# A change to a kernel

A Trainium2 kernel in raw Bass. Each change is traced through the code before it is run; then its result is given, and at the end why.

## The inputs

From the reference program:

~~~python
D_MODEL = 1024
BATCH = 1
SEQ = 512
DEPTH = 1
HEAD_DIM = 64
BLOCK = 128
RMS_EPS = 1e-6
SUBLN_EPS = 1e-5
A_HEADS = 4
A_QK = A_HEADS * 2 * HEAD_DIM
A_WIDTH = A_HEADS * 2 * HEAD_DIM
B_HEADS = 8
B_KV_HEADS = 2
B_GROUP = B_HEADS // B_KV_HEADS
B_WIDTH = B_HEADS * HEAD_DIM
B_KV = B_KV_HEADS * HEAD_DIM
WINDOW = 128
C_HEADS = 8
C_WIDTH = C_HEADS * HEAD_DIM
N_BRANCH = 3
SPLITS = (A_QK, A_QK, A_WIDTH, A_WIDTH,
          B_WIDTH, B_KV, B_KV, B_WIDTH,
          C_WIDTH, C_WIDTH, C_WIDTH, C_HEADS, C_WIDTH,
          N_BRANCH * D_MODEL)
D_IN = sum(SPLITS)
D_MIX = D_MODEL
RG_WIDTH = 3 * D_MIX // 8
HG_WIDTH = 3 * D_MIX // 8
SC_WIDTH = D_MIX - RG_WIDTH - HG_WIDTH
RG_HEADS = RG_WIDTH // HEAD_DIM
HG_HEADS = HG_WIDTH // HEAD_DIM
RG_CONV = 4
SC_CONV = 3
FFN_CONV = 3
RG_C = 8.0
HG_CHUNK = 64
D_FF = 2816
PLE_DIM = 256
EPS = 1e-6
N_PROJ = sum(PROJ_SIZES)
PROJ_SPLITS = [int(s) for s in np.cumsum(PROJ_SIZES)[:-1]]
_drawn_inputs = setup_inputs
def setup_inputs(seed=0):
    out = dict(first_inputs(seed))
    for name, value in second_inputs(seed + 1).items():
        if name != "x":
            out[name + "_2"] = value
    return out
def setup_inputs(seed=0):
    import zlib
    import numpy as np
    out = dict(_drawn_inputs(seed))
    spreads = {}
    factors = {'b_forget': 4.293,
     'lambda_k1': 5.141,
     'lambda_q2': 5.392,
     'subln_gain': 3.149,
     'sinks': 5.693,
     'rg_b_r_2': 23.66,
     'rg_b_i_2': 8.0,
     'mix_out_gain_2': 4.162,
     'norm_ffn_gain_2': 4.993,
     'final_norm_gain_2': 8.078}
    for name, (base, spread) in spreads.items():
        noise = np.random.default_rng([zlib.crc32(name.encode()), seed]).standard_normal(out[name].shape)
        drawn = base * np.exp(spread * noise) if base else spread * noise
        out[name] = __import__('jax').numpy.asarray(drawn.astype(out[name].dtype))
    for name, factor in factors.items():
        out[name] = (out[name] * factor).astype(out[name].dtype)
    return out
~~~

## The kernel

This version passes the check below. Parts that the changes do not touch are left out, as marked.

~~~python
import math
from contextlib import ExitStack
import numpy as np
import concourse.bass as bass
from concourse import mybir
F32 = mybir.dt.float32
F32R = mybir.dt.float32r
U8 = mybir.dt.uint8
ALU = mybir.AluOpType
ACT = mybir.ActivationFunctionType
P = 128
T = 512
H = T // 2
KD = 8
BLK = 4
# ... lines 16 to 21 left out
WK = [3, 4, 5, 6, 7, 0, 1, 2]
NFIRST = 5
NPAIR = 22
NR, NS, LOOK = 5, 6, 5
WARM = 8
# ... lines 27 to 32 stand in the diff
LAM_INIT = 0.8 - 0.6 * math.exp(-0.3 * 0)
# ... lines 34 to 40 left out
    at = 0
# ... lines 42 to 48 left out
NVEC = _vec_table()
# ... lines 50 to 63 stand in the diff
    tm("win", KC, 4)
# ... lines 65 to 83 left out
    for c in (GA, GB):
        for t in range(4):
            fm("win", c + P * t)
    for i, (d, n) in enumerate(TURN):
# ... lines 88 to 95 stand in the diff
    units.append([("wo", 7, P * d, P) for d in range(2)])
# ... lines 97 to 108 left out
    for d in range(NFIRST, 8):
        units.append([("wout", k, P * d, P) for k in WK])
# ... lines 111 to 119 stand in the diff
        fm("ple_g", P * d)
    return [u[i:i + n] for u in units for n in [len(u) if u[-1][3] < P else BLK] for i in range(0, len(u), n)]
# ... lines 122 to 126 left out
class Plan:
    def __init__(self):
        self.steps = []
# ... lines 130 to 136 stand in the diff
                self.load_of[p, x] = n
                if x == "A12":
# ... lines 139 to 147 left out
        for n, _ in self.units:
            self.last_load.append(max([-1 if n is None else n, *self.last_load[-1:]]))
        self.bank, self.before, self.holder, self.turn = {}, {}, {}, {}
# ... lines 151 to 155 left out
    def add(self, *step):
        self.steps.append(step)
    def take(self, ring, tile):
        banks = {"main": (0, 1, 2, 3), "first2": (0, 1), "last2": (2, 3), "ups": (0, 1, 2), "S": (), "Y": (7,), "m3": (0, 1, 2), "x5": (3, 4, 5, 6, 7),
                 "x4": (3, 4), "all": (0, 1, 2, 3, 4, 5, 6, 7)}[ring]
        if ring == "S":
            banks = self.score_banks
        if ring in ("S", "main", "first2", "last2", "ups"):
            self.hold(min(banks, key=lambda b: self.held.get(b, -1)), tile)
            return
        n = self.turn.get(ring, 0)
        self.turn[ring] = n + 1
        self.hold(banks[n % len(banks)], tile)
    def take_any(self, tile, keep=False):
        bank = min((b for b in range(8) if b not in self.kept), key=lambda b: self.held.get(b, -1))
# ... lines 171 to 177 left out
    def hold(self, bank, tile):
        self.bank[tile] = bank
        self.before[tile] = self.holder.get(bank)
        self.clock += 1
        self.held[bank] = self.clock
        self.holder[bank] = tile
# ... lines 184 to 188 left out
        u, _, begins, _ = self.where[mat, k, col]
        if begins:
            self.split_to(u + LOOK)
    def proj(self, tile, mat, col, ks=range(KD), start=True, stop=True, between=None):
        for i, k in enumerate(ks):
            self.enter(mat, k, col)
            self.add("proj", tile, mat, col, k, start and i == 0, stop and i == len(ks) - 1, i == len(ks) - 1)
            if between:
                between(i)
    def tile(self, ring, tile, mat="win", between=None):
        self.take(ring, tile)
        self.proj(tile, mat, COLUMN[tile[0]] + P * tile[1], between=between)
    def step(self):
        self.advance(self.background)
# ... lines 203 to 218 left out
    def pipeline(self, groups):
# ... lines 220 to 223 left out
        for i in range(0, n + 6, 2):
# ... lines 225 to 256 left out
                        self.add("pre", *u)
# ... lines 258 to 264 stand in the diff
    def turns(self, units):
        kind, _, j = units[0]
# ... lines 267 to 277 left out
    def stages(self):
        add, take = self.add, self.take
# ... lines 280 to 295 left out
        self.tile("S", ("qC", 0))
# ... lines 297 to 300 left out
        self.tile("S", ("qC", 1))
# ... lines 302 to 312 left out
        for half, ms in ((0, (2, 3, 0, 1)), (1, range(4))):
# ... lines 314 to 372 left out
        for d in range(3):
# ... lines 374 to 390 stand in the diff
            elif i >= 10 and i % 2 == 0:
# ... lines 392 to 394 left out
            add("up_out", n, d)
# ... lines 396 to 402 stand in the diff
            self.proj(("wo", d), "wo", P * d, range(7), stop=False)
# ... lines 404 to 411 left out
    def second(self, add, take):
        tick, take, release = self.tick, self.take_any, self.release
        def tile(name, t, between=None):
            take((name, t), keep=True)
            self.proj((name, t), "win2", COLUMN[name] + P * t, between=between)
        def tile_out(name, t, between=None):
# ... lines 418 to 526 left out
        for j in range(NPAIR):
            for half in range(2):
                take(("ffn", half, j))
                self.proj(("ffn", half, j), "ffn_up", 2816 * half + P * j)
                if j == 0 and half == 0:
                    take(("norm3",))
# ... lines 533 to 543 stand in the diff
            add("pp_out", d)
# ... lines 545 to 563 left out
        half_tile(1, 7)
        add("embed", 7, 1)
        add("last_square", 7)
        take(("norm4", 1))
        add("half_sums", 1)
        add("half_out", 1)
        add("end")
    def head_norms(self, groups):
# ... lines 572 to 584 left out
        add, take, release = self.add, self.take_any, self.release
# ... lines 586 to 600 left out
        for ps in ((0,), (1, 2)):
# ... lines 602 to 632 left out
        add = self.add
# ... lines 634 to 647 left out
        self.handles, self.points = handles, points
        self.count, self.made = {}, {}
    def up(self, name, *points, by=1):
        self.count[name] = self.count.get(name, 0) + by
        for p in points:
            self.made[p] = (name, self.count[name])
        return self.handles.get(name), by
    def at(self, *point):
        if self.points is None:
            return None, 1
        name, value = self.points.get(point, (None, 1))
        return self.handles.get(name), value
    def last(self, name):
        return self.handles.get(name), self.count[name]
class Engine:
    def __init__(self, do):
        self.do, self.passed = do, {}
    def wait_ge(self, handle, value):
        if handle is not None and self.passed.get(handle.name, 0) < value:
            self.passed[handle.name] = value
            self.do.wait_ge(handle, value)
# ... lines 669 to 674 left out
def build(nc, wall, xT, pT, vec, cst, cu8, rgw, out):
    plan = Plan()
    where, units, bank, before = plan.where, plan.units, plan.bank, plan.before
# ... lines 678 to 701 left out
    with ExitStack() as ctx:
        base = 16512
        place = {}
        def tensor_at(name, shape, dt, off):
            return nc.alloc_sbuf_tensor_at(name, shape, dt, offset=off)
# ... lines 707 to 715 left out
        def like(name, of, cols=T, dt=F32, skip=0):
            return tensor_at(name, [P, cols], dt, place[of] + skip)
# ... lines 718 to 721 left out
        whi = [ar(f"whi{i}", BLK * P + 8, F32R) for i in range(NS)]
        wlo = [ar(f"wlo{i}", BLK * P + 8, F32R) for i in range(NS)]
# ... lines 724 to 726 left out
        SM = ar("sm", 96)
        HH = ar("HH", KD * T, F32R)
        HL = ar("HL", KD * T, F32R)
        arena = ar.p
        ident, ones, bdones = (CST[:, 128 * i:128 * i + 128] for i in range(3))
        DC, DA, DB = CST[:, 384:896], CST[:, 896:1408], CST[:, 1408:1664]
# ... lines 733 to 736 left out
        eps6, eps5, one = SM[:, 0:1], SM[:, 1:2], SM[:, 2:3]
# ... lines 738 to 744 left out
        X = tensor_at("X", [P, KD * T], F32, arena)
        xk = [X[:, T * k:T * k + T] for k in range(KD)]
        hh = [HH[:, T * k:T * k + T] for k in range(KD)]
        hl = [HL[:, T * k:T * k + T] for k in range(KD)]
# ... lines 749 to 765 left out
# ... lines 766 to 775 stand in the diff
# ... lines 776 to 804 left out
        ST = a2("ST", 6 * T)
# ... lines 806 to 821 left out
        a3 = Area(arena + 4 * KD * T)
        FH = [a3(f"fh{j}", T, F32R)[:, :] for j in range(NPAIR)]
        FL = [a3(f"fl{j}", T, F32R)[:, :] for j in range(NPAIR)]
# ... lines 825 to 831 stand in the diff
# ... lines 832 to 834 left out
        t4 = [a4(f"t4{i}", T)[:, :] for i in range(4)]
# ... lines 836 to 839 left out
        def ps(*tile):
            return pb[bank[tile]][:, :]
# ... lines 842 to 867 left out
        def up(name, *points):
            return book.up(name, *points)
        def landing(name, *points):
            return book.up(name, *points, by=16)
        def at(*point):
            return book.at(*point)
        def last(name):
            return book.last(name)
# ... lines 876 to 879 left out
        def tensor(pe):
            def free(tile):
                if before[tile] is not None:
                    pe.wait_ge(*at("empty", before[tile]))
# ... lines 884 to 889 left out
            def proj(tile, mat, col, k, start, stop, ends):
                if tile[0] == "up":
                    n = tile[1].upper()
                    xh, xl, his, los = ([yhi[n, t] for t in range(4)], [ylo[n, t] for t in range(4)], "y_hi" + n,
                                        "y_lo" + n)
                else:
                    xh, xl, his, los = operands.get(tile[0], (hh, hl, "x_hi", "x_lo"))
                u, o, _, end = where[mat, k, col]
                hi, lo, b = whi[u % NS][:, o:o + P], wlo[u % NS][:, o:o + P], ps(*tile)
                if start:
                    free(tile)
# ... lines 901 to 910 stand in the diff
                pe.wait_ge(*at("warm"))
                for _ in range(WARM):
                    pe.do.matmul(pb[7][:, :], HH[:, 0:P], HH[:, 0:T], start=True, stop=True)
# ... lines 914 to 944 stand in the diff
                    for m in range(4):
                        i = pe.do.matmul(ps("kC", m), w[u % NS][:, P * m:P * m + P], x[k], start=start, stop=stop)
                        if stop and m < 3:
                            i.then_inc(*up("proj", ("full", ("kC", m))))
# ... lines 949 to 1010 left out
                    i = pe.do.matmul(ps("sums")[0:8, P * m:P * m + P], CQ[:, 8 * m:8 * m + 8], ident, start=True,
                                     stop=True)
# ... lines 1013 to 1061 left out
            def values(kind, h, i):
                n = width(kind, i) // P
                us = {"C": [("C", h - 1, i), ("C", h, i)], "A": [("A", h, i)], "B": [("B", h - 4, i), ("B", h, i)]}[kind]
                y = ("y" + kind, h if kind == "A" else h // 2 if kind == "C" else h % 4)
                if i == 0:
                    free(y)
                pe.wait_ge(*at({"C": "vC", "A": "vA", "B": "vB"}[kind], 3))
                pe.wait_ge(*at("pt", us[-1]))
                for j in range(n):
                    for kd, hd, _ in us:
                        slot, at_col = plan.slot_of[kd, hd, i]
                        pt = PTr[slot][:, at_col + P * j:at_col + P * j + P]
                        if kd == "C":
                            r = 64 * (hd % 2)
                            o, w = ps(*y)[r:r + 64, P * i:P * i + P], vC[j][:, 64 * hd:64 * hd + 64]
                        elif kd == "A":
                            o, w = ps(*y)[:, P * i:P * i + P], vA[j][:, P * hd:P * hd + P]
                        else:
                            r = 64 * (hd // 4)
                            at_key = P * (max(i - 1, 0) + j) + r
                            o, w = ps(*y)[r:r + 64, P * i:P * i + P], vB[:, at_key:at_key + 64]
                        z = pe.do.matmul(o, w, pt, start=j == 0, stop=j == n - 1)
                z.then_inc(*up("valued", *[("values", u) for u in us], *[("full", y)] * (i == 3)))
# ... lines 1085 to 1200 left out
            def half_tile(half, d):
                c = slice(H * half, H * half + H)
                b = ps("pg", d, half)[:, 0:H]
                free(("pg", d, half))
                for k in range(KD):
                    u, o, _, _ = where["ple_g", k, P * d]
                    hi, lo = whi[u % NS][:, o:o + P], wlo[u % NS][:, o:o + P]
# ... lines 1208 to 1214 left out
                z.then_inc(*up("proj", ("full", ("pg", d, half))))
            def last_sums(half):
# ... lines 1217 to 1219 left out
                pe.wait_ge(*at("sum4"))
                pe.do.matmul(b, ones, acc4[:, c], start=True, stop=False)
                pe.wait_ge(*at("sq67", 6, half))
                pe.do.matmul(b, ones, sq4[0][:, c], start=False, stop=False)
                pe.wait_ge(*at("sq67", 7, half))
                pe.do.matmul(b, ones, sq4[1][:, c], start=False, stop=True).then_inc(
                    *up("summed", ("full", ("norm4", half))))
            follow({"begin": begin, "product7": product7, "proj": proj, "kC": kc_tiles, "norm1": first_sums,
# ... lines 1228 to 1236 left out
        def scalar(a):
# ... lines 1238 to 1242 left out
            def split(u):
                load, factor = units[u]
                if load is not None:
                    n = int(plan.offset[load + 1] - plan.offset[load])
# ... lines 1247 to 1261 stand in the diff
                if x == "A11":
                    a.wait_ge(*at("product7", p, x))
                    if p:
                        a.wait_ge(*at("u3", p - 1))
                    a.do.activation(U7, b, ACT.Copy).then_inc(*up("a_c7", ("v0", p)))
                elif x == "A12":
                    a.wait_ge(*at("product7", p, x))
# ... lines 1269 to 1354 left out
                a.wait_ge(*at("full", tile))
# ... lines 1356 to 1362 left out
            def values(kind, h, i):
                if kind == "A" and i == 3:
                    a.wait_ge(*at("yA_raw", h))
                    if h >= 3:
                        a.wait_ge(*at("yA", h - 3))
                    a.do.activation(Wr[h % 3], qA[h], ACT.Square).then_inc(*up("a_gate", ("ya_square", h)))
# ... lines 1369 to 1382 left out
                a.do.activation(th, ps(name, t), ACT.Tanh, scale=0.5).then_inc(*up("a_gate", ("tanh", name, t)))
# ... lines 1384 to 1574 left out
            def product(j):
                a.wait_ge(*at("product", j))
                a.do.activation(FH[j], cv[(3 * j + 2) % 6], ACT.Copy).then_inc(*up("xhi", ("f_hi", j)))
# ... lines 1578 to 1584 stand in the diff
                a.wait_ge(*at("full", ("pp", d)))
                a.do.activation(PP[d], ps("pp", d), ACT.Copy).then_inc(
                    *up("a_out", ("pp", d), ("empty", ("pp", d))))
            def embed(d, half):
                c = slice(0, T) if d < 6 else slice(H * half, H * half + H)
                n = d if d < 6 else 2 * half + d
                y = t4[n % 4][:, 0:c.stop - c.start]
                a.wait_ge(*at("full", ("pg", d, half)))
                if n >= 4:
                    a.wait_ge(*at("embedded", *((n - 4, 0) if n - 4 < 6 else ((n - 4) % 2 + 6, (n - 10) // 2))))
                if (d, half) == (7, 1):
                    a.do.activation(y, ps("pg", d, half)[:, 0:H], ACT.Exp, scale=-1.0).then_inc(
                        *up("a_gate", ("pg_exp",), ("empty", ("pg", d, half))))
                    return
                a.do.activation(y, ps("pg", d, half)[:, 0:c.stop - c.start], ACT.Tanh, scale=0.5).then_inc(
                    *up("a_gate", ("pg_tanh", d, half), ("empty", ("pg", d, half))))
                a.wait_ge(*at("embedded", d, half))
                if d < 6:
                    if d > 2:
                        a.wait_ge(*at("sum4_step", d - 2))
                    a.do.activation(acc4 if d == 0 else sq4[(d - 1) % 2], xk[d], ACT.Square).then_inc(
                        *up("a_norm", ("sq4", d)))
                    a.do.activation(PP[d], xk[d], ACT.Copy, scale=vecs("final2", d)).then_inc(
# ... lines 1608 to 1612 left out
            def last_square(d):
# ... lines 1614 to 1616 left out
            def half_out(half):
# ... lines 1618 to 1626 left out
            follow({"begin": begin, "split": split, "t_sums": t_sums, "product7": product7, "first": first, "square": square,
# ... lines 1628 to 1634 left out
                    "far_scores": far_scores, "bv_out": bv_out, "rg_gate": rg_gate, "rg_decay": rg_decay,
# ... lines 1636 to 1642 stand in the diff
            def add(dst, x, y, *points, name="v_out"):
                v.do.tensor_tensor(dst, x, y, ALU.add).then_inc(*up(name, *points))
            def affine(dst, x, s1, s2, op0, op1, *points, name="v_small"):
                if op1 is None:
                    v.do.tensor_scalar(dst, x, s1, None, op0).then_inc(*up(name, *points))
                else:
                    v.do.tensor_scalar(dst, x, s1, s2, op0, op1).then_inc(*up(name, *points))
# ... lines 1650 to 1669 left out
            def split(u):
# ... lines 1671 to 1679 stand in the diff
                    if p:
                        v.wait_ge(*at("wlo", plan.unit_of[p - 1, "S4"]))
                    weights("S1", arrived["A21"], arrived["A22"], ALU.add)
                    v.wait_ge(*at("raw", plan.load_of[p, "A11"]))
# ... lines 1684 to 1690 stand in the diff
                    weights("S3", arrived["A11"], arrived["A21"], ALU.subtract)
# ... lines 1692 to 1716 stand in the diff
                step(x12, x22, x12, ALU.subtract)
# ... lines 1718 to 1725 stand in the diff
                    v.wait_ge(*at("product7", p, x))
                    v.do.tensor_tensor(dst, ps("acc", p, acc)[:, 0:H], y, ALU.add).then_inc(*up("v_c7", *points))
                if x == "S2":
                    v.wait_ge(*at("v0", p))
# ... lines 1730 to 1733 left out
                elif x == "S3":
                    v.wait_ge(*at(*gm_free[two]))
                    v.wait_ge(*last("v_c7"))
                    from_bank(g2[:, H:T], "d", W7)
                    from_bank(g2[:, 0:H], "d", U7, ("u3", p), ("empty", ("acc", p, "d")))
                    v.wait_ge(*last("v_c7"))
                    from_bank(g2[:, 0:H], "e", g2[:, 0:H], ("c21", p), ("empty", ("acc", p, "e")))
# ... lines 1741 to 1746 stand in the diff
# ... lines 1747 to 1794 left out
                mul(fx, ps("sums")[0:8, :], rst[0:8, :], ("empty", ("sums",)), name="v_small")
# ... lines 1796 to 1868 left out
            def values(kind, h, i):
                if i == 3:
                    g = h if kind == "A" else h // 2 if kind == "C" else h % 4
                    v.wait_ge(*at("full", ("y" + kind, g)))
                    v.do.tensor_copy(yout[kind][g], ps("y" + kind, g)).then_inc(
                        *up("v_gate", ("y%s_raw" % kind, g), ("empty", ("y" + kind, g)),
                            *[("y" + kind, g)] * (kind != "A")))
# ... lines 1876 to 1882 left out
                fused(th, th, 1.0, ps(name, t), ALU.add, ALU.mult, ("empty", (name, t)), name="v_gate")
# ... lines 1884 to 1914 left out
                fused(g, g, 1.0, ps("up", n, d), ALU.add, ALU.mult, ("empty", ("up", n, d)), name="v_up")
# ... lines 1916 to 2152 left out
                mul(z[:, 16:16 + T], ps("ffn", half, j), rff, ("empty", ("ffn", half, j)), name="v_conv")
# ... lines 2154 to 2162 left out
            def product(j):
# ... lines 2164 to 2167 left out
            def p_in():
                v.wait_ge(*at("p"))
                v.wait_ge(*at("p_hi", 0))
                v.do.tensor_tensor(PL[:, :], PR[:, :], PH[:, :].bitcast(F32), ALU.subtract).then_inc(
# ... lines 2172 to 2177 stand in the diff
                n = d if d < 6 else 2 * half + d
                y = t4[n % 4][:, 0:c.stop - c.start]
                if (d, half) == (7, 1):
                    v.wait_ge(*at("pg_exp"))
                    affine(y, y, 1.0, None, ALU.add, None, name="v_gate")
                    v.wait_ge(*last("v_gate"))
                    v.do.reciprocal(y, y).then_inc(*up("v_gate"))
                    v.wait_ge(*last("v_gate"))
                    mul(y, y, PP[7][:, c], name="v_gate")
                    v.wait_ge(*last("v_gate"))
                    add(xk[7][:, c], y, xk[7][:, c], ("embedded", 7, 1), name="v_gate")
                    return
# ... lines 2190 to 2192 left out
                v.wait_ge(*last("v_gate"))
# ... lines 2194 to 2198 left out
            def last_square(d):
# ... lines 2200 to 2202 left out
            def half_out(half):
                c, r = slice(H * half, H * half + H), ps("norm4", half)[:, 0:H]
                v.wait_ge(*at("rs4_bank", half))
                for d in range(KD):
                    if d > 5:
                        fused(PP[d][:, c], xk[d][:, c], vecs("final2", d), r, ALU.mult, ALU.mult, ("final", d, half))
                    elif d not in LAST_POOL[half]:
                        v.wait_ge(*at("x_final", d))
# ... lines 2211 to 2223 left out
        def pool(g):
            def lower(lo, x, hi, name, point):
                g.do.tensor_tensor(lo, x, hi.bitcast(F32), ALU.subtract).then_inc(*up(name, point))
            def split(u):
                load, factor = units[u]
# ... lines 2229 to 2231 left out
                    g.wait_ge(*at("raw", load))
# ... lines 2233 to 2245 stand in the diff
                for r in (0, 64):
# ... lines 2247 to 2290 left out
            def residual(k):
                g.wait_ge(*at("x_gain", k))
                g.do.tensor_tensor(xk[k], xk[k], r1, ALU.mult).then_inc(*up("g_res", ("x_res", k)))
            def head_out(k):
                if not 3 <= k < 6:
                    g.wait_ge(*at("mix_hi", k))
                    lower(mixl[k], third(U3, k) if k < 3 else scy[k - 6], mixh[k], "g_lo", ("mix_lo", k))
# ... lines 2298 to 2304 stand in the diff
                c = slice(H * half, H * half + H)
                g.wait_ge(*at("rs4", half))
                for d in LAST_POOL[half]:
                    g.wait_ge(*at("x_final", d))
                    g.do.tensor_tensor(PP[d][:, c], PP[d][:, c], rs4[:, c], ALU.mult).then_inc(
# ... lines 2310 to 2316 stand in the diff
                if n is not None:
# ... lines 2318 to 2426 left out
def kernel(**inputs):
# ... lines 2428 to 2434 left out
    win = g["w_in"][0].copy()
# ... lines 2436 to 2466 left out
    for n, a in arrays.items():
        arrays[n] = _np.ascontiguousarray(a)
        aps.append(nc.dram_tensor(f"in_{n}", a.shape, _mybir.dt.from_np(a.dtype), kind="ExternalInput").ap())
# ... lines 2470 to 2473 left out
~~~

## The check

Each version is built for the chip and then run in the instruction-level simulator with its race detector on. The run must end, and the outputs must be finite and agree with the reference within bounds. A version can fail by a data race, a semaphore race, a deadlock, NaN or inf, wrong values, a read of memory that it has not written, or a refusal by the build. The simulator fills memory that was never written with NaN and refuses most reads of bytes that still belong to an earlier tile.

## Change 1, to the kernel above

~~~diff
--- before.py
+++ after.py
@@ -27,6 +27,7 @@
 BRANCH = {"c": 2, "a": 0, "b": 1}
 TURN = [(d, n) for d in range(8) for n in "cab"]
 PAIRS = [tuple((d, BRANCH[n]) for d, n in TURN[i:i + 2]) for i in range(10, 24, 2)]
+NGATE = len(PAIRS)
 FACTORS = ("A11", "A22", "S2", "S1", "S3", "A12", "S4")
 LAST_POOL = (1, 3, 5), (3, 5)
 LNEXP, EXPTANH = "natural_log_exp_and_others", "exp_and_others"
@@ -50,14 +51,18 @@
 def gm_col(d, j):
     return GM + 1024 * j + P * d
 def quarters(p):
-    one, two = (gm_col(*x) for x in PAIRS[p])
-    return {"A11": (one, 0), "A22": (two, 4), "A21": (two, 0), "A12": (one, 4)}
+    if p < NGATE:
+        mat, (one, two) = "win", (gm_col(*x) for x in PAIRS[p])
+    else:
+        mat, one, two = "ffn_dn", 2 * P * (p - NGATE), 2 * P * (p - NGATE) + P
+    return {"A11": (mat, one, 0), "A22": (mat, two, 4), "A21": (mat, two, 0), "A12": (mat, one, 4)}
 def plan_units():
     units = []
     def fm(name, col, width=P, nk=KD):
         units.append([(name, k, col, width) for k in range(nk)])
-    def fm4(col, k0):
-        units.append([("win", k, col, P) for k in range(k0, k0 + 4)])
+    def fm4(p):
+        for mat, col, k0 in quarters(p).values():
+            units.append([(mat, k, col, P) for k in range(k0, k0 + 4)])
     def tm(name, col, nb):
         for k in range(KD):
             units.append([(name, k, col + P * e, P) for e in range(nb)])
@@ -88,8 +93,7 @@
         if i == 9:
             fm("win", gm_col(d, BRANCH[n]))
         elif i >= 10 and i % 2 == 0:
-            for col, k0 in quarters((i - 10) // 2).values():
-                fm4(col, k0)
+            fm4((i - 10) // 2)
         units.append([("up_" + n, k, P * d, P) for k in range(4)])
     for d in range(2):
         fm("wo", P * d, nk=7)
@@ -111,9 +115,13 @@
     for j in range(NPAIR):
         fm("ffn_up", P * j)
         fm("ffn_up", 2816 + P * j)
-    for d in range(8):
-        for k in range(0, NPAIR, 8):
-            units.append([("ffn_dn", kk, P * d, P) for kk in range(k, min(k + 8, NPAIR))])
+    for q in range(4):
+        if q:
+            fm4(NGATE + q)
+        for d in (2 * q, 2 * q + 1):
+            units.append([("ffn_dn", k, P * d, P) for k in range(8, NPAIR)])
+        if q == 0:
+            fm4(NGATE)
     units.append([("ple_p", k, P * d, P) for d in range(4) for k in range(2)])
     units.append([("ple_p", k, P * d, P) for d in range(4, 8) for k in range(2)])
     for d in range(8):
@@ -130,7 +138,7 @@
         self.loads = plan_units()
         self.offset = np.concatenate([[0], np.cumsum([sum(b[3] for b in u) for u in self.loads])])
         self.where, self.units, self.unit_of, self.load_of, self.last_load = {}, [], {}, {}, []
-        quarter_of = {("win", k0, col): (p, x) for p in range(len(PAIRS)) for x, (col, k0) in quarters(p).items()}
+        quarter_of = {(mat, k0, col): (p, x) for p in range(NGATE + 4) for x, (mat, col, k0) in quarters(p).items()}
         for n, blocks in enumerate(self.loads):
             if blocks[0][:3] in quarter_of:
                 p, x = quarter_of[blocks[0][:3]]
@@ -258,7 +266,8 @@
             yield
     def pair(self, p):
         for i, x in enumerate("abcde"):
-            self.hold(3 + i, ("acc", p, x))
+            if p < NGATE:
+                self.hold(3 + i, ("acc", p, x))
         for x in FACTORS:
             self.split_to(self.unit_of[p, x] + LOOK)
             self.add("product7", p, x)
@@ -374,17 +383,17 @@
             for j in range(3):
                 gm(d, j)
                 if (d, j) == (1, 1):
-                    add("t_sums", 0)
+                    add("t_sums", 0, 0)
         for t in range(4):
             gate("gateA", "yA", t)
             if t == 2:
-                add("t_sums", 1)
+                add("t_sums", 0, 1)
         for t in range(4):
             gate("gateB", "yB", t)
         while self.background:
             self.step()
         add("rg_const")
-        add("t_sums", 2)
+        add("t_sums", 0, 2)
         for i, (d, n) in enumerate(TURN):
             if i == 9:
                 gm(d, BRANCH[n])
@@ -396,7 +405,7 @@
             if n == "b":
                 add("merged", d)
                 if d == 0:
-                    add("t_sums", 3)
+                    add("t_sums", 0, 3)
         add("x_again")
         for d in range(2):
             take("main", ("wo", d))
@@ -533,11 +542,29 @@
                     add("norm3")
                 add("conv", half, j)
                 add("swish" if half == 0 else "product", j)
-        add("p_in")
-        for d in range(8):
-            take(("down", d))
-            self.proj(("down", d), "ffn_dn", P * d, range(NPAIR))
-            add("down_out", d)
+        for kp in range(4):
+            add("t_sums", 1, kp)
+        def h4(i):
+            if i % 2 and i < 12:
+                add("h4", i // 2)
+        for q in range(4):
+            one, two = 2 * q, 2 * q + 1
+            for i, t in enumerate((("down", one), ("down", two), ("dn", q, "ab"), ("dn", q, "cd"))):
+                self.hold(4 * (q % 2) + i, t)
+            if q:
+                self.pair(NGATE + q)
+            self.proj(("down", one), "ffn_dn", P * one, range(8, NPAIR), start=q == 0, stop=q > 0,
+                      between=h4 if q == 3 else None)
+            if q:
+                add("down_out", one)
+            self.proj(("down", two), "ffn_dn", P * two, range(8, NPAIR), start=q == 0 or "right", stop=q > 0)
+            if q == 0:
+                self.pair(NGATE)
+                add("down_out", one)
+                add("p_in")
+            add("down_out", two)
+        for d in (6, 7):
+            add("h4", d)
         for d in range(8):
             take(("pp", d))
             self.proj(("pp", d), "ple_p", P * d, range(2))
@@ -766,10 +793,17 @@
         TH7, TL7 = ([like(f"t7{n}{kp}", t_places[kp][x], 2 * T, F32R)[:, :] for kp in range(4)]
                     for x, n in enumerate("hl"))
         TS7 = [like(f"t7s{kp}", t_places[kp][1], 2 * T)[:, :] for kp in range(4)]
+        TH8, TL8 = ([like(f"t8{n}{kp}", x, 2 * T, F32R, skip=8 * T * kp)[:, :] for kp in range(4)]
+                    for x, n in (("HH", "h"), ("HL", "l")))
+        TS8 = [like(f"t8s{kp}", "HL", 2 * T, skip=8 * T * kp)[:, :] for kp in range(4)]
         S7 = {"S1": like("s7a", "cst", T, skip=384 * 4)[:, :], "S2": like("s7b", "cst", T, skip=896 * 4)[:, :],
               "S3": like("s7c", "PT1")[:, :]}
         S7["S4"] = S7["S1"]
+        S8 = {**S7, "S3": tensor_at("s8c", [P, T], F32, 223104)[:, :]}
         U7, W7 = like("u7", "cst", H, skip=1408 * 4)[:, :], like("w7", "W0", H)[:, :]
+        W8 = tensor_at("w8", [P, H], F32, 225152)[:, :]
+        def sums_at(p):
+            return S7 if p < NGATE else S8
         T_AT = {"S1": 0, "S3": 1, "A22": 2, "S2": 3}
         MH = tensor_at("MH", [P, KD * T], F32R, work0)
         ML = tensor_at("ML", [P, KD * T], F32R, work0 + 4 * KD * T)
@@ -825,7 +859,7 @@
         ffn_work = a3.p
         zf = [a3(f"zf{i}", T + 16) for i in range(4)]
         cv = [a3(f"cv{i}", T)[:, :] for i in range(6)]
-        assert a3.p <= 227264
+        assert a3.p <= 223104
         PR = tensor_at("PR", [P, 2 * T], F32, ffn_work)
         PH = tensor_at("PH", [P, 2 * T], F32R, ffn_work + 8 * T)
         PL = tensor_at("PL", [P, 2 * T], F32R, ffn_work + 16 * T)
@@ -901,10 +935,16 @@
                 pe.wait_ge(*at("whi", u))
                 pe.wait_ge(*at(his, k))
                 pe.wait_ge(*at(los, k))
-                pe.do.matmul(b, hi, xh[k], start=start, stop=False)
-                pe.do.matmul(b, hi, xl[k], start=False, stop=False)
+                if start == "right":
+                    l, r = slice(0, H), slice(H, T)
+                    pe.do.matmul(b[:, l], hi, xh[k][:, l], start=False, stop=False, skip_group_check=True)
+                    pe.do.matmul(b[:, r], hi, xh[k][:, r], start=True, stop=False, skip_group_check=True)
+                else:
+                    pe.do.matmul(b, hi, xh[k], start=start, stop=False, skip_group_check=tile[0] == "down")
+                pe.do.matmul(b, hi, xl[k], start=False, stop=False, skip_group_check=tile[0] == "down")
                 pe.wait_ge(*at("wlo", u))
-                m = pe.do.matmul(b, lo, xh[k], start=False, stop=stop)
+                m = pe.do.matmul(b, lo, xh[k], start=False, stop=stop, skip_group_check=tile[0] == "down")
+                ends = ends and tile not in (("down", 0), ("down", 1))
                 if end or ends:
                     m.then_inc(*up("proj", *[("used", u)] * end, *[("full", tile)] * ends))
             def begin():
@@ -914,31 +954,47 @@
             def product7(p, x):
                 u = plan.unit_of[p, x]
                 hi, lo = whi[u % NS], wlo[u % NS]
-                acc = {"A11": "a", "A22": "e", "S2": "b", "S1": "c", "S3": "d", "A12": "a", "S4": "b"}[x]
-                b = ps("acc", p, acc)[:, 0:H]
-                if x == "A12":
-                    pe.wait_ge(*at("v0", p))
-                elif x == "S4":
-                    pe.wait_ge(*at("u2", p))
+                later = []
+                if p < NGATE:
+                    g, (xhs, xls), (ths, tls) = 0, (hh, hl), (TH7, TL7)
+                    acc = {"A11": "a", "A22": "e", "S2": "b", "S1": "c", "S3": "d", "A12": "a", "S4": "b"}[x]
+                    b, starts = ps("acc", p, acc)[:, 0:H], x != "A12"
+                    if x == "A12":
+                        pe.wait_ge(*at("v0", p))
+                    elif x == "S4":
+                        pe.wait_ge(*at("u2", p))
+                    else:
+                        free(("acc", p, acc))
                 else:
-                    free(("acc", p, acc))
+                    g, (xhs, xls), (ths, tls), q = 1, (FH, FL), (TH8, TL8), p - NGATE
+                    tile, half = {"A11": (("dn", q, "ab"), 0), "S2": (("dn", q, "ab"), 1), "S1": (("dn", q, "cd"), 0),
+                                  "S3": (("dn", q, "cd"), 1), "A12": (("down", 2 * q), 0), "S4": (("down", 2 * q), 1),
+                                  "A22": (("down", 2 * q + 1), 0)}[x]
+                    b, starts = ps(*tile)[:, H * half:H * half + H], q > 0 or tile[0] == "dn"
+                    if starts:
+                        free(tile)
+                    if q == 0 and x in ("S4", "A22"):
+                        later = [("full", tile)]
                 pe.wait_ge(*at("whi", u))
                 pe.wait_ge(*at("wlo", u))
                 for k in range(4):
                     if x in T_AT:
-                        pe.wait_ge(*at("t_hi", k))
-                        pe.wait_ge(*at("t_lo", k))
+                        pe.wait_ge(*at("t_hi", g, k))
+                        pe.wait_ge(*at("t_lo", g, k))
                         c = slice(H * T_AT[x], H * T_AT[x] + H)
-                        xh, xl = TH7[k][:, c], TL7[k][:, c]
+                        xh, xl = ths[k][:, c], tls[k][:, c]
                     else:
                         n, c = (k if x == "A11" else k + 4), (slice(H, T) if x == "S4" else slice(0, H))
-                        xh, xl = hh[n][:, c], hl[n][:, c]
+                        xh, xl = xhs[n][:, c], xls[n][:, c]
+                        if g:
+                            pe.wait_ge(*at("f_hi", n))
+                            pe.wait_ge(*at("f_lo", n))
                     w = slice(P * k, P * k + P)
-                    begins = k == 0 and x != "A12"
+                    begins = k == 0 and starts
                     pe.do.matmul(b, hi[:, w], xh, start=begins, stop=False, skip_group_check=True)
                     pe.do.matmul(b, hi[:, w], xl, start=False, stop=False, skip_group_check=True)
                     m = pe.do.matmul(b, lo[:, w], xh, start=False, stop=k == 3, skip_group_check=True)
-                m.then_inc(*up("product", ("used", u), ("product7", p, x)))
+                m.then_inc(*up("product", ("used", u), ("product7", p, x), *later))
             def kc_tiles(k):
                 u = where["win", k, KC][0]
                 def term(w, x, start, stop):
@@ -1247,15 +1303,21 @@
                     x = raw[load % NR][:, 0:n]
                     a.wait_ge(*at("raw", load))
                 else:
-                    n, x = T, S7[factor[1]]
+                    n, x = T, sums_at(factor[0])[factor[1]]
                     a.wait_ge(*at("s7", *factor))
                 if u >= NS:
                     a.wait_ge(*at("used", u - NS))
                 a.do.activation(whi[u % NS][:, 0:n], x, ACT.Copy).then_inc(*up("whi", ("whi", u)))
-            def t_sums(kp):
-                a.wait_ge(*at("t_raw", kp))
-                a.do.activation(TH7[kp], TS7[kp], ACT.Copy).then_inc(*up("a_t7", ("t_hi", kp)))
+            def t_sums(g, kp):
+                a.wait_ge(*at("t_raw", g, kp))
+                a.do.activation((TH7, TH8)[g][kp], (TS7, TS8)[g][kp], ACT.Copy).then_inc(*up("a_t7", ("t_hi", g, kp)))
             def product7(p, x):
+                if p >= NGATE:
+                    if x == "A11":
+                        a.wait_ge(*at("product7", p, x))
+                        a.wait_ge(*at("u3", p - 1))
+                        a.do.activation(U7, ps("dn", p - NGATE, "ab")[:, 0:H], ACT.Copy).then_inc(*up("a_c7", ("v0", p)))
+                    return
                 one, two = PAIRS[p]
                 g1, g2 = (GMs[(3 * d + j) % 9] for d, j in PAIRS[p])
                 b = ps("acc", p, "a")[:, 0:H]
@@ -1578,7 +1640,8 @@
             def p_in():
                 a.wait_ge(*at("p"))
                 a.do.activation(PH[:, :], PR[:, :], ACT.Copy).then_inc(*up("xhi", ("p_hi", 0), ("p_hi", 1)))
-            def down_out(d):
+            def h4(d):
+                a.wait_ge(*at("product7", NGATE + 3, "S3"))
                 a.wait_ge(*at("x_down", d))
                 a.do.activation(hh[d], xk[d], ACT.Copy).then_inc(*up("xhi", ("h4_hi", d)))
             def pp_out(d):
@@ -1636,7 +1699,7 @@
                     "rg_root": rg_root, "residual": residual, "bg_out": bg_out, "ag_out": ag_out, "cb_out": cb_out,
                     "squares_b": squares_b, "square_a": square_a, "head_sums": head_sums, "head_out": head_out,
                     "wout_out": wout_out, "norm3": norm3, "swish": swish, "product": product, "p_in": p_in,
-                    "down_out": down_out, "pp_out": pp_out, "embed": embed, "last_square": last_square, "half_out": half_out})
+                    "h4": h4, "pp_out": pp_out, "embed": embed, "last_square": last_square, "half_out": half_out})
         def vector(v):
             def mul(dst, x, y, *points, name="v_out"):
                 v.do.tensor_tensor(dst, x, y, ALU.mult).then_inc(*up(name, *points))
@@ -1671,9 +1734,10 @@
                 if units[u][1] is None:
                     return
                 p, x = units[u][1]
+                sums = sums_at(p)
                 arrived = {y: raw[plan.load_of[p, y] % NR][:, 0:T] for y in ("A11", "A12", "A21", "A22")}
                 def weights(name, one, two, op):
-                    v.do.tensor_tensor(S7[name], one, two, op).then_inc(*up("v_s7", ("s7", p, name)))
+                    v.do.tensor_tensor(sums[name], one, two, op).then_inc(*up("v_s7", ("s7", p, name)))
                 if x == "S2":
                     for y in ("A22", "A21"):
                         v.wait_ge(*at("raw", plan.load_of[p, y]))
@@ -1684,7 +1748,7 @@
                     if p:
                         v.wait_ge(*at("wlo", plan.unit_of[p - 1, "S2"]))
                     v.wait_ge(*at("s7", p, "S1"))
-                    weights("S2", S7["S1"], arrived["A11"], ALU.subtract)
+                    weights("S2", sums["S1"], arrived["A11"], ALU.subtract)
                 elif x == "S3":
                     if p:
                         v.wait_ge(*at("wlo", plan.unit_of[p - 1, "S3"]))
@@ -1692,25 +1756,29 @@
                 elif x == "A12":
                     w = plan.unit_of[p, "S3"]
                     v.wait_ge(*at("whi", w))
-                    v.do.tensor_tensor(wlo[w % NS][:, 0:T], S7["S3"], whi[w % NS][:, 0:T].bitcast(F32),
+                    v.do.tensor_tensor(wlo[w % NS][:, 0:T], sums["S3"], whi[w % NS][:, 0:T].bitcast(F32),
                                        ALU.subtract).then_inc(*up("v_lo", ("wlo", w)))
                 elif x == "S4":
                     v.wait_ge(*at("raw", plan.load_of[p, "A12"]))
                     v.wait_ge(*at("wlo", plan.unit_of[p, "S1"]))
-                    weights("S4", arrived["A12"], S7["S2"], ALU.subtract)
-            def t_sums(kp):
-                x11, x12, x21, x22 = (TS7[kp][:, H * i:H * i + H] for i in range(4))
+                    weights("S4", arrived["A12"], sums["S2"], ALU.subtract)
+            def t_sums(g, kp):
+                ts, (xhs, xls) = (TS7, TS8)[g][kp], ((hh, hl), (FH, FL))[g]
+                x11, x12, x21, x22 = (ts[:, H * i:H * i + H] for i in range(4))
                 def step(dst, one, two, op, *points):
                     v.do.tensor_tensor(dst, one, two, op).then_inc(*up("v_t7", *points))
-                v.wait_ge(*at("values", *[("C", 7, 3), ("A", 3, 3), ("B", 7, 3), ("B", 7, 3)][kp:kp + 1]))
-                if kp == 2:
-                    v.wait_ge(*at("yA", 3))
-                elif kp == 3:
-                    v.wait_ge(*at("y_loB", 3))
+                if g:
+                    v.wait_ge(*at("full", ("ffn", 1, NPAIR - 1)))
+                else:
+                    v.wait_ge(*at("values", *[("C", 7, 3), ("A", 3, 3), ("B", 7, 3), ("B", 7, 3)][kp:kp + 1]))
+                    if kp == 2:
+                        v.wait_ge(*at("yA", 3))
+                    elif kp == 3:
+                        v.wait_ge(*at("y_loB", 3))
                 for i, n in enumerate((kp, kp + 4)):
-                    v.wait_ge(*at("x_lo", n))
-                    v.wait_ge(*at("x_hi", n))
-                    step(TS7[kp][:, T * i:T * i + T], hh[n].bitcast(F32), hl[n].bitcast(F32), ALU.add)
+                    v.wait_ge(*at(("x_lo", "f_lo")[g], n))
+                    v.wait_ge(*at(("x_hi", "f_hi")[g], n))
+                    step(ts[:, T * i:T * i + T], xhs[n][:, :].bitcast(F32), xls[n][:, :].bitcast(F32), ALU.add)
                 v.wait_ge(*last("v_t7"))
                 step(x11, x12, x11, ALU.subtract)
                 v.wait_ge(*last("v_t7"))
@@ -1718,8 +1786,10 @@
                 v.wait_ge(*last("v_t7"))
                 step(x22, x22, x11, ALU.subtract)
                 v.wait_ge(*last("v_t7"))
-                step(x21, x21, x22, ALU.subtract, ("t_raw", kp))
+                step(x21, x21, x22, ALU.subtract, ("t_raw", g, kp))
             def product7(p, x):
+                if p >= NGATE:
+                    return product8(p, x)
                 one, two = PAIRS[p]
                 g1, g2 = (GMs[(3 * d + j) % 9] for d, j in PAIRS[p])
                 def from_bank(dst, acc, y, *points):
@@ -1741,6 +1811,29 @@
                 elif x == "S4":
                     v.wait_ge(*at(*gm_free[one]))
                     from_bank(g1[:, H:T], "b", W7, ("c12", p), ("empty", ("acc", p, "b")))
+            def product8(p, x):
+                q = p - NGATE
+                x1, x2, left, right = xk[2 * q], xk[2 * q + 1], slice(0, H), slice(H, T)
+                def plus(dst, one, two, *points):
+                    v.do.tensor_tensor(dst, one, two, ALU.add).then_inc(*up("v_c7", *points))
+                if x == "S2":
+                    v.wait_ge(*at("v0", p))
+                    v.wait_ge(*at("product7", p, "S2"))
+                    plus(U7, ps("dn", q, "ab")[:, right], U7)
+                    plus(x1[:, left], ps("dn", q, "ab")[:, left], x1[:, left], ("empty", ("dn", q, "ab")))
+                elif x == "S1":
+                    v.wait_ge(*at("product7", p, "S1"))
+                    v.wait_ge(*last("v_c7"))
+                    plus(W8, ps("dn", q, "cd")[:, left], U7)
+                    plus(x2[:, left], x2[:, left], U7, ("u3", p))
+                    v.wait_ge(*last("v_c7"))
+                    plus(x1[:, right], x1[:, right], W8)
+                    plus(x2[:, right], x2[:, right], W8)
+                elif x == "S3":
+                    v.wait_ge(*at("product7", p, "S3"))
+                    v.wait_ge(*last("v_c7"))
+                    plus(x2[:, left], ps("dn", q, "cd")[:, right], x2[:, left])
+                    plus(x2[:, right], ps("dn", q, "cd")[:, right], x2[:, right], ("empty", ("dn", q, "cd")), ("sums8", q))
             def lam_dots():
                 lv = VEC["lam_vec"][0]
                 v.wait_ge(*at("vec"))
@@ -2172,6 +2265,7 @@
                     *up("v_lo", ("p_lo", 0), ("p_lo", 1)))
             def down_out(d):
                 v.wait_ge(*at("full", ("down", d)))
+                v.wait_ge(*at("sums8", d // 2))
                 add(xk[d], ps("down", d), xk[d], ("x_down", d), ("empty", ("down", d)))
             def embed(d, half):
                 c = slice(0, T) if d < 6 else slice(H * half, H * half + H)
@@ -2233,13 +2327,13 @@
                 elif factor[1] == "S3":
                     return
                 else:
-                    n, x = T, S7[factor[1]]
+                    n, x = T, sums_at(factor[0])[factor[1]]
                     g.wait_ge(*at("s7", *factor))
                 g.wait_ge(*at("whi", u))
                 lower(wlo[u % NS][:, 0:n], x, whi[u % NS][:, 0:n], "wlo", ("wlo", u))
-            def t_sums(kp):
-                g.wait_ge(*at("t_hi", kp))
-                lower(TL7[kp], TS7[kp], TH7[kp], "g_t7", ("t_lo", kp))
+            def t_sums(i, kp):
+                g.wait_ge(*at("t_hi", i, kp))
+                lower((TL7, TL8)[i][kp], (TS7, TS8)[i][kp], (TH7, TH8)[i][kp], "g_t7", ("t_lo", i, kp))
             def begin():
                 g.do.memset(AQ[:, :].bitcast(F32), 1.0).then_inc(*up("g_set", ("decay_ones",)))
                 g.wait_ge(*at("decay_zeros"))
@@ -2298,7 +2392,7 @@
             def product(j):
                 g.wait_ge(*at("f_hi", j))
                 lower(FL[j], cv[(3 * j + 2) % 6], FH[j], "g_lo", ("f_lo", j))
-            def down_out(d):
+            def h4(d):
                 g.wait_ge(*at("h4_hi", d))
                 lower(hl[d], xk[d], hh[d], "g_lo", ("h4_lo", d))
             def half_out(half):
@@ -2310,7 +2404,7 @@
                         *up("g_res", ("final", d, half)))
             follow({"begin": begin, "split": split, "t_sums": t_sums, "parts": parts, "x_norm": x_norm, "gate_out": gate_out, "masks_in": masks_in, "begin2": begin2,
                     "norms2": norms2, "level": level, "cv_out": cv_out, "residual": residual,
-                    "head_out": head_out, "product": product, "down_out": down_out, "half_out": half_out})
+                    "head_out": head_out, "product": product, "h4": h4, "half_out": half_out})
         def sync(s):
             freed = {}
             for u, (n, factor) in enumerate(units):
~~~

### Trace

1. The hunks in order.
 - `NGATE`, `quarters`, `fm4`, `plan_units`: the quarter scheme is extended to `ffn_dn` for four column pairs. The first 8 k blocks become units A11, A22, A21, A12; k 8..21 stay plain units. For q=0 the quarters come after the plain units, for q>0 before.
 - `Plan.__init__` and `pair`: `quarter_of` covers p 0..10; `acc` banks are held only for p < 7.
 - `stages`: `t_sums` gains a group argument.
 - `second`: new down loop with tiles `("down", one)`, `("down", two)`, `("dn", q, "ab")`, `("dn", q, "cd")` in banks 4*(q%2)+0..3. `h4` replaces the old hi/lo step of `down_out`.
 - Buffers: `TH8`, `TL8`, `TS8` over HH and HL, `s8c` at 223104, `w8` at 225152; the a3 assert drops to 223104.
 - PE `proj`: a `"right"` start; the full increment is withheld for down 0 and 1. PE `product7`: a second group with halves of the down banks.
 - Scalar, vector, pool: `t_sums(g, kp)`, `h4`, the `product7` branch, `product8`, and `down_out` waiting on `sums8`.

2. Space and aliases. `s8c` takes 512*4 = 2048 bytes, 223104 to 225152; `w8` takes 1024, to 226176, below the former bound 227264. The a3 end is arena + 16384 + 44*2048 + 4*2112 + 6*2048 = arena + 127232. The arena base depends on left-out allocations, so the assert cannot be summed. `TH8[kp]` starts at 8*512*kp = 4096*kp and holds 1024*4 bytes: four fill HH's 16384 exactly.

3. Does `TS8` overwrite HH/HL operands still in use? `TS8` and `TL8` share HL, and `TH8` shares HH, which feeds `ffn_up`. The vector writes follow `v.wait_ge(*at("full", ("ffn", 1, NPAIR - 1)))`, the last `ffn_up` matmul. The Trainium skill states that matmuls complete in program order, so earlier ones are done too. Scalar waits on `t_raw`, pool on `t_hi`, and PE on `t_hi`/`t_lo`. Closed.

4. Does `h4` overwrite `TH8` early? `a.wait_ge(*at("product7", NGATE + 3, "S3"))` waits for the last of the T_AT factors: the order is A11, A22, S2, S1, S3, A12, S4, and A12 and A11/S4 read FH/FL. Pool follows through `h4_hi`. In q=3 the hook issues `h4` for d = 0..5, which need `x_down` from q 0..2, already issued. Closed.

5. `product8`, trip q=1, p=8. Scalar copies ab left to `U7` after `u3` of p=7. S2: `U7 = ab right + U7`, then x1 left takes ab left; `v0` was met by scalar's completion. S1 waits on `last("v_c7")`, writes `W8` and x2 left with `u3`, waits, adds `W8`. S3 waits again and finishes x2 with `sums8`. `down_out` waits on `sums8`. The first p, 7, needs `("u3", 6)`, which the gate path increments in S3. Orders close.

6. The dn banks. ab is bank 4 or so plus 2: A11 starts the left half, S2 the right half. Each half is a complete four-k group before the other starts, and nothing adds to it later. A cleared bit with data kept does no harm there.

7. q=0. `("down", 0)` starts at k=8 with True over all 512 columns, stop False; `("down", 1)` likewise, since `start=q == 0 or "right"` gives True. Then `pair(7)` adds A22 to the left half of down 1, and A12 and S4 to the two halves of down 0, with `starts` False. Full is posted by S4 and A22 through `later`. The bits are set in all columns, so these accumulate. This trip is correct.

8. q=1, `("down", 3)`. The order is reversed: `pair(8)` runs first. A22 has `starts` True and writes `ps("down", 3)[:, 0:256]`. The plain projection then has `start="right"`, intended to keep the left half. What reaches PE? The plan's `proj` adds the step with `start and i == 0`. For i=0, `"right" and True` evaluates to `True`, not `"right"`; for i=1 it is False. So on PE `start == "right"` is never true.

9. Consequence: the else branch runs `pe.do.matmul(b, hi, xh[k], start=True, ...)` over all 512 columns. The Trainium skill's PSUM page says `first_mm` clears the bits and overwrites output elements. The left half's A22 product, 256 columns by 128 partitions, is replaced by the k=8 term. `free(tile)` only waits on the bank's previous holder and does not save it. A22 is read nowhere else: `product8` handles S2, S1 and S3 only, and `down_out` adds the bank once. The same happens for q=2 and q=3, so output blocks 3, 5 and 7 lose a full product in half of their columns.

10. `("down", 2)`, q=1: A12 starts the left half, then S4 starts the right half, then the plain projection has start False. The same page states that a start clears the bits of the whole 2 KiB bank. S4's start therefore clears A12's bits, and the k=8 matmul without start overwrites the left half. On that rule A12 is lost as well, in blocks 2, 4 and 6. `skip_group_check=True` means the group check raises no objection to these groups.

11. Is the lost value nonfinite or a race? All overwrites are by PE itself in its queue order, and every written element is finite. No unwritten columns are read: the full-width plain projection writes all 512, and `down_out` waits on full, posted for d ≥ 2 by the k=21 matmul.

12. Weighing. Step 8 is certain on every schedule and follows from printed lines; step 10 adds to it if the bank-wide clear is followed. The lost terms are 8 of 22 k blocks' share of a Winograd product in a residual that feeds the final norm, so the deviation should be large. The unsummed arena is only a possible earlier refusal. The forecast is finite, wrong outputs.

Verdict before the run: it gives wrong values (chance of passing: 4 in 100).

### Result

The version failed with a data race.

~~~text
PsumBankConflict: PSUM bank conflict (core 0): Activation READ(pb2) and the earlier PE WRITE(pb2) both use PSUM bank 2, partitions 0-31, and nothing orders them: the earlier instruction is PE instruction #5294 and engine Activation is only synchronized with PE instructions through #5275.
Prior Instruction I-14301 :  PE Matmult out=[dt.float32@pb2_set+256:[[512, 128], [1, 256]]] in=[dt.float32r@t8h2_154_set+768:[[1024, 128], [1, 256]], dt.float32r@whi4_58_set+256:[[520, 128], [1, 128]]] start_tensor_calc=False stop_tensor_calc=False tile_size=(128, 128) tile_position=(0, 0) 
Current Instruction I-3297 : ACT Activation wait:S[product]>=50 out=[dt.float32@u7_168_set:[[256, 128], [1, 256]]] in=[dt.float32@pb2_set:[[512, 128], [1, 256]], 0, 1, 0] func=ActivationFunctionType.Copy  update:S[a_c7]++1
~~~

## Trying a fix

Activation reads `pb2_set`, the left half of `("dn", 0, "ab")`, once `product` reaches 50, which covers PE only through #5275, the last A11 matmul. A22's 12 matmuls, six of S2 and one more lead to #5294: `t8h2`, column 768, the k=2 write into the right half at `pb2_set+256`. Disjoint columns still share the bank. The change's packing set this off, with scalar waiting on A11 alone; step 6 missed it. `product8` repeats it on `cd`: S1 reads during S3's writes. Each first reader must wait for the second product. Steps 8 and 10 remain real: starts erase A22 and A12, and even a delivered `"right"` would clear the bank's bits. A full-width first plain unit before each later pair supplies the only start.

~~~diff
--- before.py
+++ after.py
@@ -118,7 +118,9 @@
     for q in range(4):
         if q:
+            for d in (2 * q, 2 * q + 1):
+                units.append([("ffn_dn", k, P * d, P) for k in range(8, 12)])
             fm4(NGATE + q)
         for d in (2 * q, 2 * q + 1):
-            units.append([("ffn_dn", k, P * d, P) for k in range(8, NPAIR)])
+            units.append([("ffn_dn", k, P * d, P) for k in range(12 if q else 8, NPAIR)])
         if q == 0:
             fm4(NGATE)
@@ -553,10 +555,13 @@
                 self.hold(4 * (q % 2) + i, t)
             if q:
+                for d in (one, two):
+                    self.proj(("down", d), "ffn_dn", P * d, range(8, 12), stop=False)
                 self.pair(NGATE + q)
-            self.proj(("down", one), "ffn_dn", P * one, range(8, NPAIR), start=q == 0, stop=q > 0,
+            ks = range(12 if q else 8, NPAIR)
+            self.proj(("down", one), "ffn_dn", P * one, ks, start=q == 0, stop=q > 0,
                       between=h4 if q == 3 else None)
             if q:
                 add("down_out", one)
-            self.proj(("down", two), "ffn_dn", P * two, range(8, NPAIR), start=q == 0 or "right", stop=q > 0)
+            self.proj(("down", two), "ffn_dn", P * two, ks, start=q == 0, stop=q > 0)
             if q == 0:
                 self.pair(NGATE)
@@ -564,5 +569,5 @@
                 add("p_in")
             add("down_out", two)
-        for d in (6, 7):
+        for d in (5, 6, 7):
             add("h4", d)
         for d in range(8):
@@ -936,10 +941,5 @@
                 pe.wait_ge(*at(his, k))
                 pe.wait_ge(*at(los, k))
-                if start == "right":
-                    l, r = slice(0, H), slice(H, T)
-                    pe.do.matmul(b[:, l], hi, xh[k][:, l], start=False, stop=False, skip_group_check=True)
-                    pe.do.matmul(b[:, r], hi, xh[k][:, r], start=True, stop=False, skip_group_check=True)
-                else:
-                    pe.do.matmul(b, hi, xh[k], start=start, stop=False, skip_group_check=tile[0] == "down")
+                pe.do.matmul(b, hi, xh[k], start=start, stop=False, skip_group_check=tile[0] == "down")
                 pe.do.matmul(b, hi, xl[k], start=False, stop=False, skip_group_check=tile[0] == "down")
                 pe.wait_ge(*at("wlo", u))
@@ -971,5 +971,5 @@
                                   "S3": (("dn", q, "cd"), 1), "A12": (("down", 2 * q), 0), "S4": (("down", 2 * q), 1),
                                   "A22": (("down", 2 * q + 1), 0)}[x]
-                    b, starts = ps(*tile)[:, H * half:H * half + H], q > 0 or tile[0] == "dn"
+                    b, starts = ps(*tile)[:, H * half:H * half + H], tile[0] == "dn"
                     if starts:
                         free(tile)
@@ -1315,5 +1315,5 @@
                 if p >= NGATE:
                     if x == "A11":
-                        a.wait_ge(*at("product7", p, x))
+                        a.wait_ge(*at("product7", p, "S2"))
                         a.wait_ge(*at("u3", p - 1))
                         a.do.activation(U7, ps("dn", p - NGATE, "ab")[:, 0:H], ACT.Copy).then_inc(*up("a_c7", ("v0", p)))
@@ -1823,5 +1823,5 @@
                     plus(x1[:, left], ps("dn", q, "ab")[:, left], x1[:, left], ("empty", ("dn", q, "ab")))
                 elif x == "S1":
-                    v.wait_ge(*at("product7", p, "S1"))
+                    v.wait_ge(*at("product7", p, "S3"))
                     v.wait_ge(*last("v_c7"))
                     plus(W8, ps("dn", q, "cd")[:, left], U7)
~~~

Both readers now follow the last PE write to their dn bank, and every down bank has one full-width start, as in the correct q=0 trip. Units and projections change order together; ten remaining k blocks leave `h4` 5 to the final loop. Deadlock is the main new risk, but LOOK likely splits the awaited factors before the wait. The repeated full point follows the `wo` pattern. Hidden aliases in left-out allocations could still show another race. Chance of passing: 70 in 100.

The patched version deadlocked.

~~~text
DeadlockException: Deadlock detected!
simulate(): machine quiescent with 8 timeline(s) still parked — deadlock:
  Core 0: SP waits for DVE, DVE waits for SP.
  Core 0: SP is stuck at I-1063 (DMACopy, kernel.py:2428): v_s7 (Sem156) is 34 and must be >= 35. DVE I-5981 (TensorTensor, kernel.py:1740) would add 1, but comes 3 instructions after I-5977, where DVE is stuck; 9 more instructions would add to it.
  Core 0: DVE is stuck at I-5977 (EventSemaphore, just before kernel.py:2264): landed_p (Sem107) is 0 and must be >= 16. SP I-1068 (DMACopy, kernel.py:2465) would add 16, but comes 3 instructions after I-1063, where SP is stuck.
  Core 0: PL is stuck at I-7424 (TensorTensor, kernel.py:2320): whi (Sem133) is 368 and must be >= 369. ACT I-3316 (Activation, kernel.py:1310) would add 1, but comes 1 instruction after I-3314, where ACT is stuck; 59 more instructions would add to it.
[cut]
~~~

### A second try, on top of the first

The bank conflict is gone: the run reaches `p_in`, after `pair(NGATE)`. The first patch then shows a fault of order. DVE sits at `landed_p`, 0 of 16. SP's p copy, I-1068, stands behind I-1063, which needs `v_s7` 35. Eight finished pairs give 32, and the lookahead of S4 in pair 7 adds S1 and S2 of pair 8: 34. LOOK is 5, and the two plain units that the first patch put before A11 leave S2 as the fifth unit; formerly S3, the 35th sum, was reached. Hence that sum stands behind `p_in`, while the copy of p likely has a place in the load order. Pool's wait for `whi` 369 likely follows from this; the rest is cut. `p_in` must come later: only the `pp` projections use it, so after the last `h4` suffices.

~~~diff
--- before.py
+++ after.py
@@ -567,8 +567,8 @@
                 self.pair(NGATE)
                 add("down_out", one)
-                add("p_in")
             add("down_out", two)
         for d in (5, 6, 7):
             add("h4", d)
+        add("p_in")
         for d in range(8):
             take(("pp", d))
~~~

DVE now reaches the S3 sum of pair 8 without waiting for p, so SP gets past I-1063 and issues the copy. Scalar and vector keep their order within the step, and the `pp` matmuls still follow it. PR, PH and PL lie over the conv buffers, which the down loop does not use. Remaining risks are a copy of p tied to a later event in left-out lines, and aliases or values not yet reached. Chance of passing: 77 in 100.

The patched version passed the check.

The run confirms the ordered bank reads and the later `p_in`; the patched version was not run on a chip. The starts, changed beside the waits, were not proven alone. It cures the conflict, giving up Scalar's copy beside S2, vector's S1 sums beside S3, and `p_in` beside the down loop; one plain unit per tile now precedes each later pair. Try two's unit order and place for the p copy rest on left-out lines.

## Why change 1 failed

The deciding rule goes by bank and quadrant: two engines may not access one bank × quadrant at the same time, even at disjoint columns. It comes from the message and from the Trainium skill's PSUM page. Before the change the gate path kept A11 and S2 in separate banks, `"a"` and `"b"`, and A12, which returned to `"a"`, waited for `v0`. A chip would be harmed whenever the accesses overlap: the page gives error 1004 and mostly wrong reads.

The second fault, which by the second try's count of units the first try brought in, has its own rule. Change 1 alone stopped before it could reach that point. Each queue runs in program order, so a wait must not stand ahead of work that the awaited queue itself needs before it can post. Vector's wait for p stood ahead of a weight sum, and SP needed that sum before it could issue the copy of p.

The trace in hindsight. Step 6 stopped short. Its sentence "Each half is a complete four-k group before the other starts" is true, but the step asked only about cleared bits, never whether another engine reads the bank meanwhile. Step 5 checked `U7`'s data order but not the bank, so its "Orders close" is false for the reads of `ab` and `cd` alike, and step 11 dismissed a race by looking at PE alone. Step 7 called the q=0 trip correct, yet the reported conflict is in that trip's pair, p=7; only its accumulation into the two `down` banks holds. Step 12 therefore forecast finite, wrong outputs where the run stopped on a race. The map putting A11 and S2 both in `("dn", q, "ab")`, read with the order in `FACTORS`, showed the overlap.

Steps 8 to 10 stand from the code and the PSUM page, though no run tested them alone: `"right" and i == 0` becomes True at i=0, losing A22, and S4's start clears A12's bits. The patched version has neither fault: one full-width start opens each `down` bank, and the factors add to it. Step 12's "8 of 22 k blocks' share" is loose: each lost product multiplies four blocks of weights.

To carry over. When a change packs two accumulators that had separate PSUM banks into column halves of one bank, check that every read or write of one half is ordered against every access by another engine to the other half, wherever the two share a quadrant.
